# Reworked start-up of the hybrid layer (gain broadcast through the PE, reordered first projection) and a shorter final-norm tail

A Trainium2 kernel in Tile, reviewed for correctness before it was run.

## The reference

~~~python
import jax, jax.numpy as jnp
from jax import lax
import numpy as np
D_MODEL = 1024
BATCH = 1
SEQ = 512
DEPTH = 1
N_META = 16
HGRN_DK = 128
HGRN_HEADS = D_MODEL // HGRN_DK
HGRN_DV = D_MODEL // HGRN_HEADS
HGRN_WIDTH = HGRN_HEADS * HGRN_DK
CHUNK = 64
POOL_WINDOWS = (2, 4, 8, 16)
POOL_GROUPS = len(POOL_WINDOWS)
POOL_GROUP_DIM = 128
POOL_WIDTH = POOL_GROUPS * POOL_GROUP_DIM
D_FF = -(-8 * D_MODEL // (3 * 256)) * 256
EPS = 1e-6
SPLIT_SIZES = (HGRN_WIDTH, HGRN_WIDTH, HGRN_HEADS * HGRN_DV, HGRN_HEADS * HGRN_DV,
               POOL_WIDTH, D_MODEL, D_MODEL)
SPLIT_POINTS = tuple(int(v) for v in np.cumsum(SPLIT_SIZES)[:-1])
IN_WIDTH = int(sum(SPLIT_SIZES))
kernel_name = "hgrn2_pool_gated_hybrid"
def rmsnorm(x, g):
    xf = x.astype(jnp.float32)
    y = xf * lax.rsqrt(jnp.mean(xf * xf, axis=-1, keepdims=True) + EPS)
    return (y * g.astype(jnp.float32)).astype(x.dtype)
def hgrn2_chunked(q, k, v, log_f):
    B, L, H, DK = q.shape
    DV = v.shape[-1]
    nc = L // CHUNK
    def to_chunks(t):
        return t.reshape(B, nc, CHUNK, H, t.shape[-1]).transpose(1, 0, 3, 2, 4)
    qc, kc, vc, gc = to_chunks(q), to_chunks(k), to_chunks(v), to_chunks(log_f)
    causal = jnp.tril(jnp.ones((CHUNK, CHUNK), dtype=bool))[None, None, :, :, None]
    def step(S, inp):
        qi, ki, vi, gi = inp
        b = jnp.cumsum(gi, axis=2)
        b_last = b[:, :, -1:, :]
        o_inter = jnp.einsum('bhtd,bhde->bhte', qi * jnp.exp(b), S)
        diff = b[:, :, :, None, :] - b[:, :, None, :, :]
        decay = jnp.exp(jnp.where(causal, diff, -jnp.inf))
        scores = jnp.einsum('bhtd,bhsd,bhtsd->bhts', qi, ki, decay)
        o_intra = jnp.einsum('bhts,bhse->bhte', scores, vi)
        S_new = (jnp.exp(b_last)[:, :, 0, :, None] * S
                 + jnp.einsum('bhsd,bhse->bhde', ki * jnp.exp(b_last - b), vi))
        return S_new, o_inter + o_intra
    S0 = jnp.zeros((B, H, DK, DV), dtype=jnp.float32)
    _, o = lax.scan(step, S0, (qc, kc, vc, gc))
    return o.transpose(1, 0, 3, 2, 4).reshape(B, L, H, DV)
def causal_multiscale_pool(u):
    B, L, _ = u.shape
    uf = u.astype(jnp.float32).reshape(B, L, POOL_GROUPS, POOL_GROUP_DIM)
    cs = jnp.cumsum(uf, axis=1)
    pos = jnp.arange(1, L + 1, dtype=jnp.float32)
    outs = []
    for gi, w in enumerate(POOL_WINDOWS):
        c = cs[:, :, gi]
        shifted = jnp.pad(c, ((0, 0), (w, 0), (0, 0)))[:, :L]
        cnt = jnp.minimum(pos, float(w))[None, :, None]
        outs.append((c - shifted) / cnt - uf[:, :, gi])
    return jnp.stack(outs, axis=2)
def setup_inputs(seed: int = 0) -> dict:
    key = jax.random.key(seed)
    ks = jax.random.split(key, 17)
    f32 = jnp.float32
    def w(k, shape, fan_in):
        return jax.random.normal(k, shape, f32) * (fan_in ** -0.5)
    def gain(k, shape):
        return 1.0 + 0.02 * jax.random.normal(k, shape, f32)
    return {
        "x": jax.random.normal(ks[0], (BATCH, SEQ, D_MODEL), f32),
        "meta_tokens": jax.random.normal(ks[1], (N_META, D_MODEL), f32),
        "norm_mix_g": gain(ks[2], (DEPTH, D_MODEL)),
        "w_in": w(ks[3], (DEPTH, D_MODEL, IN_WIDTH), D_MODEL),
        "lb_raw": 0.5 * jax.random.normal(ks[4], (DEPTH + 1, HGRN_WIDTH), f32),
        "hgrn_norm_g": gain(ks[5], (DEPTH, HGRN_DV)),
        "pool_w": w(ks[6], (DEPTH, POOL_GROUPS, POOL_GROUP_DIM, POOL_GROUP_DIM), POOL_GROUP_DIM),
        "pool_scale": gain(ks[7], (DEPTH, POOL_WIDTH)),
        "w_branch_a": w(ks[8], (DEPTH, HGRN_HEADS * HGRN_DV, D_MODEL), HGRN_HEADS * HGRN_DV),
        "w_branch_b": w(ks[9], (DEPTH, POOL_WIDTH, D_MODEL), POOL_WIDTH),
        "w_out": w(ks[10], (DEPTH, D_MODEL, D_MODEL), D_MODEL),
        "norm_ffn_g": gain(ks[11], (DEPTH, D_MODEL)),
        "w_ffn_gate": w(ks[12], (DEPTH, D_MODEL, D_FF), D_MODEL),
        "w_ffn_up": w(ks[13], (DEPTH, D_MODEL, D_FF), D_MODEL),
        "w_ffn_down": w(ks[14], (DEPTH, D_FF, D_MODEL), D_FF),
        "norm_final_g": gain(ks[15], (D_MODEL,)),
    }
def reference(x, meta_tokens, norm_mix_g, w_in, lb_raw, hgrn_norm_g, pool_w, pool_scale,
              w_branch_a, w_branch_b, w_out, norm_ffn_g, w_ffn_gate, w_ffn_up, w_ffn_down,
              norm_final_g):
    f32 = jnp.float32
    B = x.shape[0]
    meta = jnp.broadcast_to(meta_tokens[None].astype(x.dtype), (B, N_META, D_MODEL))
    h = jnp.concatenate([meta, x], axis=1)
    L = h.shape[1]
    pad = CHUNK - N_META
    lb_all = jnp.cumsum(jax.nn.softmax(lb_raw.astype(f32), axis=0), axis=0)
    def front_pad_heads(t):
        return jnp.pad(t, ((0, 0), (pad, 0), (0, 0))).reshape(B, pad + L, HGRN_HEADS, -1)
    for l in range(DEPTH):
        n = rmsnorm(h, norm_mix_g[l])
        proj = n @ w_in[l]
        zq, zf, zi, zog, zpool, zga, zgb = jnp.split(proj, SPLIT_POINTS, axis=-1)
        lb = lb_all[l]
        q = jax.nn.silu(zq.astype(f32))
        f = lb + (1.0 - lb) * jax.nn.sigmoid(zf.astype(f32))
        k = 1.0 - f
        log_f = jnp.log(f)
        v = zi.astype(f32)
        o = hgrn2_chunked(front_pad_heads(q), front_pad_heads(k),
                          front_pad_heads(v), front_pad_heads(log_f))[:, pad:]
        o = rmsnorm(o, hgrn_norm_g[l]).reshape(B, L, HGRN_HEADS * HGRN_DV)
        y_a = (o * jax.nn.silu(zog.astype(f32))).astype(h.dtype)
        pooled = causal_multiscale_pool(zpool)
        y_b = jnp.einsum('blgc,gcd->blgd', pooled, pool_w[l].astype(f32)).reshape(B, L, POOL_WIDTH)
        y_b = (y_b * pool_scale[l].astype(f32)).astype(h.dtype)
        merged = (jax.nn.sigmoid(zga) * (y_a @ w_branch_a[l])
                  + jax.nn.sigmoid(zgb) * (y_b @ w_branch_b[l]))
        h = h + merged @ w_out[l]
        n2 = rmsnorm(h, norm_ffn_g[l])
        h = h + (jax.nn.silu(n2 @ w_ffn_gate[l]) * (n2 @ w_ffn_up[l])) @ w_ffn_down[l]
    return rmsnorm(h, norm_final_g)[:, N_META:]
_drawn_inputs = setup_inputs
def setup_inputs(seed=0):
    import zlib
    import numpy as np
    out = dict(_drawn_inputs(seed))
    spreads = {}
    factors = {'meta_tokens': 2.872,
     'norm_mix_g': 4.128,
     'lb_raw': 3.059,
     'hgrn_norm_g': 23.577,
     'pool_scale': 22.086,
     'norm_ffn_g': 15.952,
     'norm_final_g': 8.171}
    for name, (base, spread) in spreads.items():
        noise = np.random.default_rng([zlib.crc32(name.encode()), seed]).standard_normal(out[name].shape)
        drawn = base * np.exp(spread * noise) if base else spread * noise
        out[name] = __import__('jax').numpy.asarray(drawn.astype(out[name].dtype))
    for name, factor in factors.items():
        out[name] = (out[name] * factor).astype(out[name].dtype)
    return out
~~~

## The kernel before

This version passed the check below.

~~~python
from contextlib import ExitStack
import concourse.bass as bass
import concourse.tile as tile
from concourse import mybir
from concourse.masks import make_identity
from concourse._compat import with_exitstack
F32 = mybir.dt.float32
F32R = mybir.dt.float32r
I32 = mybir.dt.int32
AF = mybir.ActivationFunctionType
ALU = mybir.AluOpType
AX = mybir.AxisListType
P = 128
D = 1024
T = 512
NM = 16
TT = T + NM
KT = D // P
NH = 8
NG = 4
NC = T // P
POOL = 512
DFF = 2816
NF = DFF // P
EPS = 1e-6
O_Q, O_F, O_I, O_OG, O_P, O_GA, O_GB = 0, 1024, 2048, 3072, 4096, 4608, 5632
def f32(ap):
    return ap.bitcast(F32)
@with_exitstack
def hybrid_layer(ctx: ExitStack, tc: tile.TileContext, x, meta_tokens, norm_mix_g, w_in, lb_raw,
                 hgrn_norm_g, pool_w, pool_scale, w_branch_a, w_branch_b, w_out, norm_ffn_g,
                 w_ffn_gate, w_ffn_up, w_ffn_down, norm_final_g, out):
    nc = tc.nc
    cst = ctx.enter_context(tc.tile_pool(name="cst", bufs=1))
    wp = ctx.enter_context(tc.tile_pool(name="wp", bufs=3))
    big = ctx.enter_context(tc.tile_pool(name="big", bufs=1))
    g4 = ctx.enter_context(tc.tile_pool(name="g4", bufs=22))
    sm = ctx.enter_context(tc.tile_pool(name="sm", bufs=2))
    psm = ctx.enter_context(tc.tile_pool(name="psm", bufs=5, space=bass.MemoryType.PSUM))
    psh = ctx.enter_context(tc.tile_pool(name="psh", bufs=3, space=bass.MemoryType.PSUM))
    w_in = w_in[0]
    w_branch_a, w_branch_b, w_out = w_branch_a[0], w_branch_b[0], w_out[0]
    w_ffn_gate, w_ffn_up, w_ffn_down = w_ffn_gate[0], w_ffn_up[0], w_ffn_down[0]
    def g4t(name, dt=F32, shape=(P, 1024)):
        return g4.tile(list(shape), dt, tag="g4", name=name)
    def t5(name, cols=T):
        return sm.tile([P, TT], F32, tag="t5", name=name, bufs=8)[:, 0:cols]
    def bank(pool, name):
        return pool.tile([P, 512], F32, tag=pool.name, name=name)
    xt = []
    for c in range(NC):
        t = g4t(f"x{c}")
        xt.append(t)
    xm = g4t("xm")
    gmb = g4t("gmb")
    prow = cst.tile([32, P], F32, name="prow")
    pw = cst.tile([P, 4, P], F32, name="pw")
    def load_x(c):
        nc.sync.dma_start(xt[c], x[0, c * P:(c + 1) * P, :])
    ident = cst.tile([P, P], F32, name="ident")
    make_identity(nc, ident)
    mhalf = cst.tile([P, 4], F32, name="mhalf")
    nc.gpsimd.memset(mhalf, -0.5)
    mask = cst.tile([P, 7, 64], F32, name="mask")
    maski = mask.bitcast(I32)
    def keep(m, nb, h, step, lo, hi):
        m = m.rearrange("p (b h) -> p b h", h=h)
        nc.gpsimd.affine_select(out=m, in_=m, compare_op=ALU.is_ge, fill=0.0, base=-lo,
                                pattern=[[-step, nb], [0, h]], channel_multiplier=1)
        nc.gpsimd.affine_select(out=m, in_=m, compare_op=ALU.is_ge, fill=0.0, base=hi,
                                pattern=[[step, nb], [0, h]], channel_multiplier=-1)
    def make_masks():
        nc.gpsimd.memset(mask, 1.0)
        keep(mask[:, 0, :], 64, 1, 2, 0, 0)
        keep(mask[:, 1, :], 64, 1, 2, 0, 0)
        keep(mask[:, 2, :], 64, 1, 2, 1, 1)
        for li, h in enumerate((2, 4, 8, 16)):
            keep(mask[:, 3 + li, :], 64 // h, h, 2 * h, 0, h - 1)
    class Weights:
        def __init__(self):
            self.src, self.raw, self.parts, self.used = [], [], [], 0
        def add(self, src, kt, cols):
            self.src.append((src, kt, cols))
        def load(self, n):
            while len(self.raw) < min(n, len(self.src)):
                i = len(self.raw)
                src, kt, cols = self.src[i]
                raw = wp.tile([P, kt, cols], F32, tag="wr", name=f"wr{i}")
                nc.sync.dma_start(raw, src.rearrange("(k p) c -> p k c", p=P))
                self.raw.append(raw)
        def split(self, n):
            n = min(n, len(self.src))
            self.load(n)
            while len(self.parts) < n:
                self.high()
                self.low()
        def high(self):
            i = len(self.parts)
            _, kt, cols = self.src[i]
            h = wp.tile([P, kt, cols], F32R, tag="wh", name=f"wh{i}")
            nc.scalar.copy(out=h, in_=self.raw[i])
            self.parts.append([h])
        def low(self, eng=nc.vector):
            i = len(self.parts) - 1
            _, kt, cols = self.src[i]
            l = wp.tile([P, kt, cols], F32R, tag="wl", name=f"wl{i}")
            eng.tensor_sub(l, self.raw[i], f32(self.parts[i][0]))
            self.parts[i].append(l)
        def get(self, ahead=1):
            i = self.used
            self.used += 1
            self.split(i + 1 + ahead)
            self.load(i + 3 + ahead)
            return self.parts[i]
    W = Weights()
    def add_rows(w, rows, c0, cols, kn):
        for r in range(0, rows, kn * P):
            W.add(w[r:r + kn * P, c0:c0 + cols], kn, cols)
    def mm3(ps, sh, sl, mh, ml, first=True, last=True):
        nc.tensor.matmul(ps, sh, mh, start=first, stop=False)
        nc.tensor.matmul(ps, sh, ml, start=False, stop=False)
        nc.tensor.matmul(ps, sl, mh, start=False, stop=last)
    def rstd_of(ss, n, dim, name, rows=P):
        r = sm.tile([P, 4], F32, tag="rstd", name=name, bufs=6)
        nc.gpsimd.tensor_scalar(out=r[:rows, :n], in0=ss[:rows], scalar1=1.0 / dim, scalar2=EPS,
                                op0=ALU.mult, op1=ALU.add)
        nc.gpsimd.tensor_tensor(out=r[:rows, :n], in0=r[:rows, :n], in1=mhalf[:rows, :n], op=ALU.pow)
        return r
    def add_branch_b(j):
        add_rows(w_in, D, O_GB + j * 256, 256, 4)
        add_rows(w_branch_b, POOL, j * 256, 256, 4)
    def add_group(g):
        for o in (O_F, O_I, O_Q):
            add_rows(w_in, D, o + g * 256, 256, 4)
    add_group(0)
    for j in range(2):
        add_rows(w_in, D, O_P + j * 256, 256, 4)
    add_group(1)
    add_branch_b(0)
    add_branch_b(1)
    add_group(2)
    add_branch_b(2)
    add_group(3)
    add_branch_b(3)
    for j in range(4):
        add_rows(w_in, D, O_OG + j * 256, 256, 4)
    for j in range(4):
        add_rows(w_in, D, O_GA + j * 256, 256, 4)
        add_rows(w_branch_a, D, j * 256, 256, 4)
    for half in range(2):
        add_rows(w_out, D, half * 512, 512, 2)
    for j in range(NF // 2):
        add_rows(w_ffn_gate, D, j * 256, 256, 4)
        add_rows(w_ffn_up, D, j * 256, 256, 4)
    for half in range(2):
        add_rows(w_ffn_down, DFF, half * 512, 512, 2)
    nTh = big.tile([P, KT, TT], F32R, tag="bigA", name="nTh")
    nTl = big.tile([P, KT, TT], F32R, tag="bigB", name="nTl")
    def squares(src, rows, name):
        sq = g4t(f"sq_{name}")
        ss = sm.tile([P, 1], F32, tag="ss", name=f"ss_{name}", bufs=4)
        nc.scalar.activation(sq[:rows], src[:rows], AF.Square, accum_out=ss[:rows])
        return rstd_of(ss, 1, D, f"r_{name}", rows)
    def scale_rows(src, r, rows, gb, name):
        n = g4t(f"n_{name}")
        for q in range(2):
            qs = slice(q * 512, (q + 1) * 512)
            nc.vector.scalar_tensor_tensor(out=n[:rows, qs], in0=src[:rows, qs], scalar=r[:rows, 0:1],
                                           in1=gb[:rows, qs], op0=ALU.mult, op1=ALU.mult)
        return n
    def norm_rows(src, rows, gb, name):
        return scale_rows(src, squares(src, rows, name), rows, gb, name)
    def transposes(n, rows, name, q, pool=psh):
        ps = bank(pool, f"tp_{name}{q}")
        for j in range(4):
            k = 4 * q + j
            nc.tensor.transpose(ps[:, j * P:j * P + rows], n[:rows, k * P:(k + 1) * P],
                                ident[:rows, :rows])
        return ps.rearrange("p (k t) -> p k t", t=P)[:, :, :rows]
    def high_part(v, rows, th, col, q):
        nc.scalar.copy(out=th[:, 4 * q:4 * q + 4, col:col + rows], in_=v)
    def low_part(v, rows, th, tl, col, q):
        nc.vector.tensor_sub(tl[:, 4 * q:4 * q + 4, col:col + rows], v,
                             f32(th[:, 4 * q:4 * q + 4, col:col + rows]))
    def to_feature_major(n, rows, th, tl, col, name):
        for q in range(2):
            v = transposes(n, rows, name, q)
            high_part(v, rows, th, col, q)
            low_part(v, rows, th, tl, col, q)
    load_x(0)
    nc.sync.dma_start(gmb, norm_mix_g[0].partition_broadcast(P))
    load_x(1)
    W.load(1)
    nc.sync.dma_start(prow[0:16], lb_raw.rearrange("l (h p) -> (l h) p", p=P))
    nc.sync.dma_start(prow[16:20], pool_scale.rearrange("l (h p) -> (l h) p", p=P))
    nc.sync.dma_start(prow[20:21], hgrn_norm_g)
    nc.sync.dma_start(prow[21:29], norm_mix_g.rearrange("l (h p) -> (l h) p", p=P))
    load_x(2)
    W.load(2)
    nc.sync.dma_start(xm[:NM], meta_tokens)
    load_x(3)
    W.load(3)
    nc.sync.dma_start(pw, pool_w[0].rearrange("g c d -> c g d"))
    par = cst.tile([P, 29], F32, name="par")
    lmx = cst.tile([P, 8], F32, name="lmx")
    le = cst.tile([P, 16], F32, name="le")
    lb = cst.tile([P, 8], F32, name="lb")
    oml = cst.tile([P, 8], F32, name="oml")
    pscale = par[:, 16:20]
    hgain = par[:, 20:21]
    def load_parameters():
        pps = bank(psm, "pps")
        nc.tensor.transpose(pps[:, 0:29], prow[0:29, :], ident[0:29, 0:29])
        nc.vector.tensor_copy(par, pps[:, 0:29])
    def parameters():
        nc.vector.tensor_tensor(lmx, par[:, 0:8], par[:, 8:16], ALU.max)
        nc.vector.tensor_sub(le[:, 0:8], par[:, 0:8], lmx)
        nc.vector.tensor_sub(le[:, 8:16], par[:, 8:16], lmx)
        nc.scalar.activation(le, le, AF.Exp)
        nc.vector.tensor_add(oml, le[:, 0:8], le[:, 8:16])
        nc.vector.reciprocal(oml, oml)
        nc.vector.tensor_mul(lb, le[:, 0:8], oml)
        nc.vector.tensor_scalar(out=oml, in0=lb, scalar1=-1.0, scalar2=1.0, op0=ALU.mult, op1=ALU.add)
    NT = lambda k: (nTh[:, k, :], nTl[:, k, :])
    def pair(hs, ls):
        def f(k):
            ts = slice((k % 2) * T, (k % 2 + 1) * T)
            return hs[k // 2][:, ts], ls[k // 2][:, ts]
        return f
    def product(name, mov, nk, done, cuts=((0, T),)):
        pss = [[bank(psm, f"pj_{name}{j}{i}")[:, 0:b - a] for i, (a, b) in enumerate(cuts)] for j in range(2)]
        for k0 in range(0, nk, 4):
            wh, wl = W.get()
            for j in range(2):
                js = slice(j * P, (j + 1) * P)
                for k in range(4):
                    mh, ml = mov(k0 + k)
                    for ps, (a, b) in zip(pss[j], cuts):
                        mm3(ps, wh[:, k, js], wl[:, k, js], mh[:, a:b], ml[:, a:b],
                            k0 + k == 0, k0 + k == nk - 1)
                    yield
                if k0 + 4 == nk:
                    done(j, pss[j])
    CUT = 256
    METAS = ((0, CUT), (CUT, TT))
    oT = [None] * NG
    grp = [None] * NG
    def load_group(g, first=False):
        F, kk, qq = g4t(f"F{g}"), g4t(f"k{g}"), g4t(f"q{g}")
        Fm = sm.tile([P, 2, NM], F32, tag="Fm", name=f"Fm{g}")
        km = sm.tile([P, 2, NM], F32, tag="km", name=f"km{g}")
        vt = big.tile([P, D], F32, tag=f"tok{g}", name=f"v{g}")
        vm = sm.tile([NM, 2 * P], F32, tag="vm", name=f"vm{g}")
        grp[g] = F, kk, qq, Fm, km, vt, vm
        def f_done(hh, ps):
            hd = 2 * g + hh
            p0, p1 = ps
            fv = F[:, hh * T:(hh + 1) * T]
            nc.scalar.activation(fv[:, 0:CUT], p0, AF.Sigmoid)
            nc.scalar.activation(fv[:, CUT:T], p1[:, 0:T - CUT], AF.Sigmoid)
            nc.scalar.activation(Fm[:, hh, :], p1[:, T - CUT:TT - CUT], AF.Sigmoid)
            for t, o in ((fv, kk[:, hh * T:(hh + 1) * T]), (Fm[:, hh, :], km[:, hh, :])):
                nc.vector.tensor_scalar(out=t, in0=t, scalar1=oml[:, hd:hd + 1],
                                        scalar2=lb[:, hd:hd + 1], op0=ALU.mult, op1=ALU.add)
                nc.vector.tensor_scalar(out=o, in0=t, scalar1=-1.0, scalar2=1.0,
                                        op0=ALU.mult, op1=ALU.add)
        if first:
            yield from first_product(f_done)
        else:
            yield from product(f"f{g}", NT, KT, f_done, METAS)
        vT = []
        def v_done(hh, ps):
            t = t5(f"vT{g}{hh}", TT)
            nc.scalar.copy(out=t[:, 0:CUT], in_=ps[0])
            nc.scalar.copy(out=t[:, CUT:TT], in_=ps[1])
            vT.append(t)
        yield from product(f"v{g}", NT, KT, v_done, METAS)
        def q_done(hh, ps):
            sg = t5(f"sgq{g}{hh}")
            nc.scalar.activation(sg, ps[0], AF.Sigmoid)
            nc.vector.tensor_mul(qq[:, hh * T:(hh + 1) * T], ps[0], sg)
        for i, _ in enumerate(product(f"q{g}", NT, KT, q_done)):
            yield
            if i in (4, 5):
                pt = bank(psh, f"pvt{g}{i}")
                for c2 in range(2):
                    for hh in range(2):
                        c = 2 * (i - 4) + c2
                        nc.tensor.transpose(pt[:, c2 * 256 + hh * P:c2 * 256 + (hh + 1) * P],
                                            vT[hh][:, c * P:(c + 1) * P], ident)
                nc.scalar.copy(out=vt[:, (i - 4) * 512:(i - 3) * 512], in_=pt)
            elif i == 6:
                pt = bank(psh, f"pvm{g}")
                for hh in range(2):
                    nc.tensor.transpose(pt[:NM, hh * P:(hh + 1) * P], vT[hh][:, T:TT], ident)
                nc.vector.tensor_copy(vm, pt[:NM, 0:2 * P])
    def first_product(done):
        pss = [[bank(psm, f"pj_f0{j}{i}")[:, 0:b - a] for i, (a, b) in enumerate(METAS)] for j in range(2)]
        order = {mybir.EngineType.PE, mybir.EngineType.Activation, mybir.EngineType.DVE, mybir.EngineType.Pool}
        mk = tc.manual_schedule(engines=order)
        mk.__enter__()
        warm = bank(psh, "warm")
        for i in range(30):
            nc.tensor.transpose(warm[:, 0:P], ident, ident)
        def hl(v, rows, col, q):
            high_part(v, rows, nTh, col, q)
            low_part(v, rows, nTh, nTl, col, q)
        def part(i, b, passes=range(3)):
            a, e = METAS[i]
            h, l = W.parts[b]
            for p in passes:
                for j in range(2):
                    js = slice(j * P, (j + 1) * P)
                    for k in range(4):
                        mh, ml = NT(4 * b + k)
                        nc.tensor.matmul(pss[j][i], (h, l, h)[p][:, k, js], (mh, mh, ml)[p][:, a:e],
                                         start=b == 0 and p == 0 and k == 0, stop=b == 1 and p == 2 and k == 3)
        r0 = squares(xt[0], P, "x0")
        r1 = squares(xt[1], P, "x1")
        n0 = scale_rows(xt[0], r0, P, gmb, "x0")
        v00 = transposes(n0, P, "x0", 0)
        v01 = transposes(n0, P, "x0", 1)
        high_part(v00, P, nTh, 0, 0)
        high_part(v01, P, nTh, 0, 1)
        n1 = scale_rows(xt[1], r1, P, gmb, "x1")
        low_part(v00, P, nTh, nTl, 0, 0)
        low_part(v01, P, nTh, nTl, 0, 1)
        W.high()
        W.low(nc.gpsimd)
        hl(transposes(n1, P, "x1", 0), P, P, 0)
        hl(transposes(n1, P, "x1", 1), P, P, 1)
        r2 = squares(xt[2], P, "x2")
        load_parameters()
        part(0, 0)
        W.high()
        W.low()
        n2_ = scale_rows(xt[2], r2, P, gmb, "x2")
        r3 = squares(xt[3], P, "x3")
        rm = squares(xm, NM, "m")
        part(0, 1, (0, 1))
        n3 = scale_rows(xt[3], r3, P, gmb, "x3")
        nm_ = g4t("n_m")
        nc.vector.tensor_scalar(out=nm_[:NM], in0=xm[:NM], scalar1=rm[:NM, 0:1], scalar2=None, op0=ALU.mult)
        v20 = transposes(n2_, P, "x2", 0)
        v21 = transposes(n2_, P, "x2", 1)
        high_part(v20, P, nTh, 2 * P, 0)
        high_part(v21, P, nTh, 2 * P, 1)
        part(0, 1, (2,))
        mt = g4t("mt")[:, 0:KT * NM].rearrange("p (k t) -> p k t", t=NM)
        tm = bank(psh, "tp_m").rearrange("p (k t) -> p k t", t=NM)[:, 0:KT, :]
        for k in range(KT):
            nc.tensor.transpose(tm[:, k, :], nm_[:NM, k * P:(k + 1) * P], ident[:NM, :NM])
        nc.vector.tensor_tensor(mt, tm, par[:, 21:29].unsqueeze(2).to_broadcast([P, KT, NM]), ALU.mult)
        nc.scalar.copy(out=nTh[:, :, T:TT], in_=mt)
        low_part(v20, P, nTh, nTl, 2 * P, 0)
        low_part(v21, P, nTh, nTl, 2 * P, 1)
        hl(transposes(n3, P, "x3", 0), P, 3 * P, 0)
        hl(transposes(n3, P, "x3", 1), P, 3 * P, 1)
        nc.vector.tensor_sub(nTl[:, :, T:TT], mt, f32(nTh[:, :, T:TT]))
        parameters()
        W.high()
        W.low()
        part(1, 0)
        part(1, 1)
        W.used = 2
        W.load(5)
        for j in range(2):
            done(j, pss[j])
        make_masks()
        mk.__exit__(None, None, None)
        yield
    def halves(ap, h):
        v = ap.rearrange("p (b two h) -> p b two h", two=2, h=h)
        return v[:, :, 0, :], v[:, :, 1, :]
    def totals(t, h, n, out):
        a, b = halves(t, 1)
        nc.vector.tensor_mul(out, a[:, :, 0], b[:, :, 0])
    def widen(t, h, k, q=None):
        a, b = halves(t, 1)
        if q is not None:
            q1 = halves(q, h)[1]
            nc.vector.tensor_tensor(q1, q1, a.to_broadcast(list(q1.shape)), ALU.mult)
        k0 = halves(k, h)[0]
        nc.vector.tensor_tensor(k0, k0, b.to_broadcast(list(k0.shape)), ALU.mult)
    def hgrn(g):
        F, kk, qq, Fm, km, vt, vm = grp[g]
        scT, Q, tt = g4t(f"scT{g}"), g4t(f"Q{g}"), g4t(f"tt{g}")
        tot = {1: F}
        off = 0
        for h in (2, 4, 8, 16, 32, 64, 128):
            tot[h] = tt[:, off:off + 1024 // h]
            off += 1024 // h
        nc.vector.tensor_mul(Q, qq, F)
        M1, M2 = g4t(f"M1{g}").rearrange("p (i c) -> p i c", c=P), g4t(f"M2{g}").rearrange("p (i c) -> p i c", c=P)
        qe, qo = halves(qq, 1)
        per = lambda ap: ap.rearrange("p (i b) h -> p i b h", i=8)
        nc.scalar.copy(out=M1[:, :, 0:64], in_=per(qe)[:, :, :, 0])
        nc.scalar.copy(out=M1[:, :, 64:P], in_=per(halves(Q, 1)[1])[:, :, :, 0])
        nc.scalar.copy(out=M2[:, :, 0:64], in_=per(qo)[:, :, :, 0])
        totals(F, 1, 1024, tot[2])
        kmf = km.rearrange("p a m -> p (a m)")
        tm = Fm.rearrange("p a m -> p (a m)")
        for h in (1, 2, 4, 8):
            widen(tm, h, kmf)
            if h < 8:
                t2 = sm.tile([P, 16 // h], F32, tag="tm", name=f"tm{g}_{h}")
                totals(tm, h, 32 // h, t2)
                tm = t2
        yield
        sc4 = scT.rearrange("p (i c) -> p i c", c=P)
        for h in (1, 2, 4, 8, 16, 32, 64):
            Mx = {1: M1, 2: M2}.get(h)
            if Mx is not None:
                pss = [bank(psh, f"psc{g}_{h}{i}") for i in range(2)]
                for i in range(8):
                    nc.tensor.matmul(pss[i // 4][:, (i % 4) * P:(i % 4 + 1) * P], kk[:, i * P:(i + 1) * P],
                                     Mx[:, i, :], start=True, stop=True)
            elif h <= 16:
                ps = bank(psh, f"psc{g}_{h}")
                q1 = halves(Q, h)[1].rearrange("p (i b) h -> p i b h", i=8)
                for i in range(8):
                    nc.tensor.matmul(ps[:, i * 64:(i + 1) * 64], kk[:, i * P:(i + 1) * P], q1[:, i],
                                     start=True, stop=True)
            else:
                ps = bank(psh, f"psc{g}_{h}")
                for i in range(8):
                    for b in range(0, P, 2 * h):
                        o = i * P + b
                        nc.tensor.matmul(ps[b:b + h, i * h:(i + 1) * h], kk[:, o:o + h],
                                         Q[:, o + h:o + 2 * h], start=True, stop=True)
            if h == 4:
                pk = bank(psh, f"pkm{g}")
                for hh in range(2):
                    nc.tensor.transpose(pk[:NM, hh * P:(hh + 1) * P], km[:, hh, :], ident)
                kmT = sm.tile([NM, 2 * P], F32, tag="kmT", name=f"kmT{g}", bufs=1)
                nc.vector.tensor_copy(kmT, pk[:NM, 0:2 * P])
            if h == 16:
                pS = bank(psh, f"pS{g}")
                for hh in range(2):
                    hs = slice(hh * P, (hh + 1) * P)
                    nc.tensor.matmul(pS[:, hs], kmT[:, hs], vm[:, hs], start=True, stop=True)
                S = sm.tile([P, 2 * P], F32, tag="S", name=f"S{g}_0", bufs=5)
                nc.vector.tensor_copy(S, pS[:, 0:2 * P])
                Ss = [S]
            widen(tot[h], h, kk, Q)
            if h > 1:
                totals(tot[h], h, 1024 // h, tot[2 * h])
            if h == 1:
                nc.scalar.copy(out=M2[:, :, 64:P].rearrange("p i (b h) -> p i b h", h=2), in_=per(halves(Q, 2)[1]))
                for i in range(2):
                    nc.vector.tensor_tensor(
                        sc4[:, 4 * i:4 * i + 4, :].rearrange("p i (b two) -> p i two b", two=2),
                        pss[i].rearrange("p (i two b) -> p i two b", i=4, two=2),
                        mask[:, 0:2, :].unsqueeze(1).to_broadcast([P, 4, 2, 64]), ALU.mult)
            elif h == 2:
                for i in range(2):
                    o = sc4[:, 4 * i:4 * i + 4, :]
                    v = pss[i].rearrange("p (i two b) -> p i two b", i=4, two=2)
                    nc.vector.copy_predicated(
                        o.rearrange("p i (b two) -> p i b two", two=2)[:, :, :, 1],
                        maski[:, 2, :].unsqueeze(1).to_broadcast([P, 4, 64]), v[:, :, 0, :])
                    nc.vector.copy_predicated(
                        o.rearrange("p i (b two h) -> p i b two h", two=2, h=2)[:, :, :, 1, :],
                        maski[:, 3, :].rearrange("p (b h) -> p b h", h=2).unsqueeze(1).to_broadcast([P, 4, 32, 2]),
                        v[:, :, 1, :].rearrange("p i (b h) -> p i b h", h=2))
            elif h <= 16:
                li = {4: 4, 8: 5, 16: 6}[h]
                nc.vector.copy_predicated(
                    sc4.rearrange("p i (b two h) -> p i b two h", two=2, h=h)[:, :, :, 1, :],
                    maski[:, li, :].rearrange("p (b h) -> p b h", h=h).unsqueeze(1).to_broadcast([P, 8, 64 // h, h]),
                    ps.rearrange("p (i b h) -> p i b h", i=8, h=h))
            else:
                for b in range(0, P, 2 * h):
                    nc.scalar.copy(out=sc4[b:b + h, :, b + h:b + 2 * h],
                                   in_=ps[b:b + h, 0:8 * h].rearrange("p (i c) -> p i c", i=8))
            yield
        khT = g4t(f"khT{g}")
        pt = [bank(psh, f"pkt{g}_{i}") for i in range(2)]
        for c in range(3):
            for hh in range(2):
                nc.tensor.transpose(pt[c // 2][:, (c % 2) * 256 + hh * P:(c % 2) * 256 + (hh + 1) * P],
                                    kk[:, hh * T + c * P:hh * T + (c + 1) * P], ident)
        nc.scalar.copy(out=khT[:, 0:512], in_=pt[0])
        nc.scalar.copy(out=khT[:, 512:768], in_=pt[1][:, 0:256])
        yield
        pU = [bank(psh, f"pU{g}_{i}") for i in range(2)]
        for c in range(3):
            for hh in range(2):
                nc.tensor.matmul(pU[c // 2][:, (c % 2) * 256 + hh * P:(c % 2) * 256 + (hh + 1) * P],
                                 khT[:, c * 256 + hh * P:c * 256 + (hh + 1) * P],
                                 vt[:, c * 256 + hh * P:c * 256 + (hh + 1) * P], start=True, stop=True)
        for c in range(3):
            S2 = sm.tile([P, 2 * P], F32, tag="S", name=f"S{g}_{c + 1}", bufs=5)
            for hh in range(2):
                hs = slice(hh * P, (hh + 1) * P)
                e = hh * 4 + c
                nc.vector.scalar_tensor_tensor(
                    out=S2[:, hs], in0=Ss[c][:, hs], scalar=tot[128][:, e:e + 1],
                    in1=pU[c // 2][:, (c % 2) * 256 + hh * P:(c % 2) * 256 + (hh + 1) * P],
                    op0=ALU.mult, op1=ALU.add)
            Ss.append(S2)
        yield
        on = g4t(f"on{g}")
        for cp in range(2):
            po = bank(psh, f"po{g}_{cp}")
            for c2 in range(2):
                c = 2 * cp + c2
                for hh in range(2):
                    dst = po[:, c2 * 256 + hh * P:c2 * 256 + (hh + 1) * P]
                    ts = slice(hh * T + c * P, hh * T + (c + 1) * P)
                    nc.tensor.matmul(dst, Q[:, ts], Ss[c][:, hh * P:(hh + 1) * P], start=True, stop=False)
                    nc.tensor.matmul(dst, scT[:, ts], vt[:, c * 256 + hh * P:c * 256 + (hh + 1) * P],
                                     start=False, stop=True)
            sq = t5(f"osq{g}_{cp}")
            nc.scalar.activation(sq, po, AF.Square)
            ss = sm.tile([P, 4], F32, tag="oss", name=f"oss{g}_{cp}")
            nc.vector.reduce_sum(ss, sq.rearrange("p (i e) -> p i e", e=P), axis=AX.X)
            r = rstd_of(ss, 4, P, f"or{g}_{cp}")
            nc.vector.tensor_tensor(on[:, cp * 512:(cp + 1) * 512].rearrange("p (i e) -> p i e", e=P),
                                    po.rearrange("p (i e) -> p i e", e=P),
                                    r[:, 0:4].unsqueeze(2).to_broadcast([P, 4, P]), ALU.mult)
        yield
        og = g4t(f"oT{g}")
        for hh in range(2):
            pt = bank(psh, f"pot{g}_{hh}")
            for c in range(4):
                nc.tensor.transpose(pt[:, c * P:(c + 1) * P], on[:, c * 256 + hh * P:c * 256 + (hh + 1) * P], ident)
            nc.scalar.activation(og[:, hh * T:(hh + 1) * T], pt, AF.Copy, scale=hgain)
        oT[g] = og
    ybh, ybl, mB = [None] * 2, [None] * 2, [None] * 4
    pls = [None] * 4
    def pool_sums(i):
        def p_done(j, ps):
            g = 2 * i + j
            win = 2 << g
            p0, p1 = ps
            u = t5(f"u{g}", TT)
            nc.scalar.copy(out=u[:, NM:NM + CUT], in_=p0)
            nc.scalar.copy(out=u[:, NM + CUT:TT], in_=p1[:, 0:T - CUT])
            nc.scalar.copy(out=u[:, 0:NM], in_=p1[:, T - CUT:TT - CUT])
            s, lo = u, 0
            for e in range(g + 1):
                st = 1 << e
                lo2 = lo + st if e < g else NM
                s2 = t5(f"us{g}_{e}", TT)
                nc.vector.tensor_add(s2[:, lo2:TT], s[:, lo2:TT], s[:, lo2 - st:TT - st])
                s, lo = s2, lo2
            pl = t5(f"pl{g}")
            nc.vector.scalar_tensor_tensor(out=pl, in0=s[:, NM:TT], scalar=1.0 / win, in1=u[:, NM:TT],
                                           op0=ALU.mult, op1=ALU.subtract)
            pls[g] = pl
        yield from product(f"p{i}", NT, KT, p_done, METAS)
    def pool_mix(i):
        ybh[i], ybl[i] = g4t(f"ybh{i}", F32R), g4t(f"ybl{i}", F32R)
        for j in range(2):
            g = 2 * i + j
            py = bank(psm, f"py{g}")
            nc.tensor.matmul(py, pw[:, g, :], pls[g], start=True, stop=True)
            yh = ybh[i][:, j * T:(j + 1) * T]
            nc.scalar.activation(yh, py, AF.Copy, scale=pscale[:, g:g + 1])
            nc.vector.scalar_tensor_tensor(out=ybl[i][:, j * T:(j + 1) * T], in0=py,
                                           scalar=pscale[:, g:g + 1], in1=f32(yh),
                                           op0=ALU.mult, op1=ALU.subtract)
            yield
    def gates(name):
        sgs = []
        def done(i, ps):
            sg = t5(f"sg{name}{i}")
            nc.scalar.activation(sg, ps[0], AF.Sigmoid)
            sgs.append(sg)
        return sgs, done
    def branch_b(j):
        sgs, done = gates(f"b{j}")
        yield from product(f"gb{j}", NT, KT, done)
        mB[j] = g4t(f"mB{j}")
        yield from product(f"b{j}", pair(ybh, ybl), 4, lambda i, ps: nc.vector.tensor_mul(
            mB[j][:, i * T:(i + 1) * T], ps[0], sgs[i]))
    yah, yal = [None] * 4, [None] * 4
    def gate_a(j):
        yah[j], yal[j] = g4t(f"yah{j}", F32R), g4t(f"yal{j}", F32R)
        def done(i, ps):
            sg, ya = t5(f"sgo{j}{i}"), t5(f"ya{j}{i}")
            ts = slice(i * T, (i + 1) * T)
            nc.scalar.activation(sg, ps[0], AF.Sigmoid)
            nc.vector.tensor_mul(ya, ps[0], sg)
            nc.vector.tensor_mul(ya, ya, oT[j][:, ts])
            nc.scalar.copy(out=yah[j][:, ts], in_=ya)
            nc.vector.tensor_sub(yal[j][:, ts], ya, f32(yah[j][:, ts]))
        yield from product(f"og{j}", NT, KT, done)
    def chain(*gens):
        for s in gens:
            yield from s
    def run(gen):
        for _ in gen:
            pass
    def weave(a, b, n):
        for _ in a:
            for _ in range(n):
                next(b, None)
        run(b)
    run(load_group(0, True))
    weave(hgrn(0), chain(pool_sums(0), pool_sums(1), pool_mix(0), load_group(1)), 7)
    weave(hgrn(1), chain(pool_mix(1), branch_b(0), branch_b(1), load_group(2)), 9)
    weave(hgrn(2), chain(branch_b(2), load_group(3)), 6)
    weave(hgrn(3), chain(branch_b(3), gate_a(0), gate_a(1), gate_a(2)), 6)
    run(gate_a(3))
    mh, ml = [None] * 4, [None] * 4
    def merge(j):
        sgs, done = gates(f"a{j}")
        yield from product(f"ga{j}", NT, KT, done)
        mh[j], ml[j] = g4t(f"mh{j}", F32R), g4t(f"ml{j}", F32R)
        def a_done(i, ps):
            ts = slice(i * T, (i + 1) * T)
            m = t5(f"m{j}{i}")
            nc.vector.tensor_mul(m, ps[0], sgs[i])
            nc.vector.tensor_add(m, m, mB[j][:, ts])
            nc.scalar.copy(out=mh[j][:, ts], in_=m)
            nc.vector.tensor_sub(ml[j][:, ts], m, f32(mh[j][:, ts]))
        yield from product(f"a{j}", pair(yah, yal), KT, a_done)
    for j in range(4):
        run(merge(j))
    def token_major(nk, st, evac, name, together=3, cut=False):
        nb = nk // 2
        for half in range(2):
            halved = cut and half == 1
            ps = [bank(psm, f"p{name}{half}_{c}") for c in range(NC)]
            p2 = bank(psh, f"p{name}_h") if halved else None
            def part(c, b, w, ends=None):
                if ends is None and halved and c == NC - 1:
                    part(c, b, w, (0, 256))
                    part(c, b, w, (256, 512))
                    return
                a, e = ends or (0, 512)
                pt = (p2 if a > 0 else ps[c])[:, 0:e - a]
                for k in range(2):
                    kk = 2 * b + k
                    sh, sl = st(kk)
                    cs = slice(c * P, (c + 1) * P)
                    first, last = kk == 0, kk == nk - 1
                    nc.tensor.matmul(pt, sh[:, cs], w[0][:, k, a:e], start=first, stop=False)
                    nc.tensor.matmul(pt, sh[:, cs], w[1][:, k, a:e], start=False, stop=False)
                    nc.tensor.matmul(pt, sl[:, cs], w[0][:, k, a:e], start=False, stop=last)
            nl = together if half == 1 else 1
            for b in range(nb - nl):
                w = W.get()
                for c in range(NC):
                    part(c, b, w)
            ws = [W.get(min(1, nl - 1 - i)) for i in range(nl)]
            for c in range(NC):
                if halved and c == NC - 1:
                    for a, pt in ((0, ps[c]), (256, p2)):
                        for i in range(nl):
                            part(c, nb - nl + i, ws[i], (a, a + 256))
                        evac(half, c, pt, a, a + 256)
                    break
                for i in range(nl):
                    part(c, nb - nl + i, ws[i])
                evac(half, c, ps[c])
    h1, xr = [], []
    for c in range(NC):
        t = g4t(f"xr{c}")
        nc.sync.dma_start(t, x[0, c * P:(c + 1) * P, :])
        xr.append(t)
        h1.append(big.tile([P, D], F32, tag=f"tok{c}", name=f"h1_{c}"))
    gfb = g4t("gfb")
    nc.sync.dma_start(gfb, norm_ffn_g[0].partition_broadcast(P))
    n2h = big.tile([P, KT, TT], F32R, tag="bigA", name="n2h")
    n2l = big.tile([P, KT, TT], F32R, tag="bigB", name="n2l")
    n2 = [None] * NC
    def ev_out(half, c, ps):
        hs = slice(half * 512, (half + 1) * 512)
        nc.vector.tensor_add(h1[c][:, hs], ps, xr[c][:, hs])
        if half == 1:
            n2[c] = norm_rows(h1[c], P, gfb, f"h{c}")
            if c > 0:
                to_feature_major(n2[c - 1], P, n2h, n2l, (c - 1) * P, f"h{c - 1}")
    token_major(KT, pair(mh, ml), ev_out, "o")
    N2 = lambda k: (n2h[:, k, :], n2l[:, k, :])
    hidh, hidl = [], []
    for j in range(NF // 2):
        sgs = []
        def g_done(i, ps):
            sg = t5(f"sf{j}{i}")
            nc.scalar.activation(sg, ps[0], AF.Silu)
            sgs.append(sg)
        if j == 0:
            ws = [W.get(1 - i) for i in range(2)]
            pss = [bank(psm, f"pj_fg0{i}") for i in range(2)]
            for a in (0, 256):
                if a:
                    to_feature_major(n2[3], P, n2h, n2l, 3 * P, "h3")
                for i in range(2):
                    for k in range(KT):
                        w, cs = ws[k // 4], slice(i * P, (i + 1) * P)
                        mv, lv = N2(k)
                        mm3(pss[i][:, a:a + 256], w[0][:, k % 4, cs], w[1][:, k % 4, cs],
                            mv[:, a:a + 256], lv[:, a:a + 256], k == 0, k == KT - 1)
            for i in range(2):
                g_done(i, [pss[i]])
        else:
            run(product(f"fg{j}", N2, KT, g_done))
        hidh.append(g4t(f"hidh{j}", F32R))
        hidl.append(g4t(f"hidl{j}", F32R))
        def u_done(i, ps):
            ts = slice(i * T, (i + 1) * T)
            hv = t5(f"hv{j}{i}")
            nc.vector.tensor_mul(hv, ps[0], sgs[i])
            nc.scalar.copy(out=hidh[j][:, ts], in_=hv)
            nc.vector.tensor_sub(hidl[j][:, ts], hv, f32(hidh[j][:, ts]))
        run(product(f"fu{j}", N2, KT, u_done))
    gnb = big.tile([P, D], F32, tag="bigA", name="gnb")
    nc.sync.dma_start(gnb, norm_final_g.partition_broadcast(P))
    fss = [cst.tile([P, 3], F32, name=f"fss{c}") for c in range(NC)]
    def finish(c, i):
        ss = sm.tile([P, 1], F32, tag="ss", name=f"fs{c}", bufs=4)
        nc.vector.tensor_add(ss, fss[c][:, 0:1], fss[c][:, i:i + 1])
        r = rstd_of(ss, 1, D, f"fr{c}")
        for q in range(2):
            qs = slice(q * 512, (q + 1) * 512)
            if q == 0 and c == NC - 1:
                nc.scalar.activation(h1[c][:, qs], h1[c][:, qs], AF.Copy, scale=r[:, 0:1])
            else:
                nc.vector.scalar_tensor_tensor(out=h1[c][:, qs], in0=h1[c][:, qs], scalar=r[:, 0:1],
                                               in1=gnb[:, qs], op0=ALU.mult, op1=ALU.mult)
            nc.sync.dma_start(out[0, c * P:(c + 1) * P, qs], h1[c][:, qs])
    def ev_down(half, c, ps, a=0, e=512):
        hs = slice(half * 512 + a, half * 512 + e)
        nc.vector.tensor_add(h1[c][:, hs], ps[:, 0:e - a], h1[c][:, hs])
        sq = t5(f"fsq{half}{c}{a}", e - a)
        i = 0 if half == 0 else 1 if a == 0 else 2
        nc.scalar.activation(sq, h1[c][:, hs], AF.Square, accum_out=fss[c][:, i:i + 1])
        if half == 0:
            if c == NC - 1:
                nc.vector.tensor_mul(h1[c][:, 0:512], h1[c][:, 0:512], gnb[:, 0:512])
        elif c < NC - 2:
            finish(c, 1)
        elif c == NC - 1 and a == 0:
            finish(c - 1, 1)
            nc.vector.tensor_add(fss[c][:, 0:1], fss[c][:, 0:1], fss[c][:, 1:2])
        elif c == NC - 1:
            finish(c, 2)
    token_major(NF, pair(hidh, hidl), ev_down, "d", cut=True)
_INS = ['x', 'meta_tokens', 'norm_mix_g', 'w_in', 'lb_raw', 'hgrn_norm_g', 'pool_w', 'pool_scale',
        'w_branch_a', 'w_branch_b', 'w_out', 'norm_ffn_g', 'w_ffn_gate', 'w_ffn_up', 'w_ffn_down',
        'norm_final_g']
_OUTS = [((1, 512, 1024), 'float32')]
def kernel(**inputs):
    import numpy as _np
    import concourse.bacc as _bacc
    import concourse.tile as _tile
    from concourse import mybir as _mybir
    from concourse.bass_utils import run_bass_kernel_spmd as _run
    nc = _bacc.Bacc("TRN2", target_bir_lowering=False, num_devices=1)
    arrays, args = {}, []
    for name in _INS:
        a = _np.ascontiguousarray(inputs[name])
        arrays[f"in_{name}_dram"] = a
        args.append(nc.dram_tensor(f"in_{name}_dram", a.shape, _mybir.dt.from_np(a.dtype), kind="ExternalInput").ap())
    for i, (shape, dtype) in enumerate(_OUTS):
        dt = _mybir.dt.from_np(_np.dtype(dtype))
        args.append(nc.dram_tensor(f"out_{i}_dram", shape, dt, kind="ExternalOutput").ap())
    with _tile.TileContext(nc) as tc:
        hybrid_layer(tc, *args)
    r = _run(nc, [arrays], core_ids=[0])
    got = tuple(r.results[0][f"out_{i}_dram"] for i in range(len(_OUTS)))
    return got[0]
~~~

## The change

The start-up no longer waits for a 128-partition broadcast DMA of the mix-norm gain. It loads one row, broadcasts it with a K=1 matmul against ones, and copies the result out of PSUM, with fewer warm-up transposes. Inside the manually ordered block, transposes, high/low splits and weight splits are interleaved again so that PE, ScalarE and VectorE wait less on each other, and the meta transposes move to the other PSUM pool. In the final norm, the 1/1024 factor goes into the Square's scale and EPS is added after the first half, so `finish` needs one Pool operation fewer.

~~~diff
--- before.py
+++ after.py
@@ -53,8 +53,11 @@
         xt.append(t)
     xm = g4t("xm")
     gmb = g4t("gmb")
     prow = cst.tile([32, P], F32, name="prow")
+    grow = g4t("grow")[0:1, :]
+    ones1 = cst.tile([1, P], F32, name="ones1")
+    nc.vector.memset(ones1, 1.0)
     pw = cst.tile([P, 4, P], F32, name="pw")
     def load_x(c):
         nc.sync.dma_start(xt[c], x[0, c * P:(c + 1) * P, :])
     ident = cst.tile([P, P], F32, name="ident")
@@ -186,10 +189,10 @@
         for q in range(2):
             v = transposes(n, rows, name, q)
             high_part(v, rows, th, col, q)
             low_part(v, rows, th, tl, col, q)
+    nc.sync.dma_start(grow, norm_mix_g)
     load_x(0)
-    nc.sync.dma_start(gmb, norm_mix_g[0].partition_broadcast(P))
     load_x(1)
     W.load(1)
     nc.sync.dma_start(prow[0:16], lb_raw.rearrange("l (h p) -> (l h) p", p=P))
     nc.sync.dma_start(prow[16:20], pool_scale.rearrange("l (h p) -> (l h) p", p=P))
@@ -299,9 +302,14 @@
         order = {mybir.EngineType.PE, mybir.EngineType.Activation, mybir.EngineType.DVE, mybir.EngineType.Pool}
         mk = tc.manual_schedule(engines=order)
         mk.__enter__()
         warm = bank(psh, "warm")
-        for i in range(30):
+        for i in range(8):
+            nc.tensor.transpose(warm[:, 0:P], ident, ident)
+        gps = [bank(psh, f"gps{q}") for q in range(2)]
+        for q in range(2):
+            nc.tensor.matmul(gps[q], ones1, grow[:, q * 512:(q + 1) * 512], start=True, stop=True)
+        for i in range(4):
             nc.tensor.transpose(warm[:, 0:P], ident, ident)
         def hl(v, rows, col, q):
             high_part(v, rows, nTh, col, q)
             low_part(v, rows, nTh, nTl, col, q)
@@ -316,51 +324,62 @@
                         nc.tensor.matmul(pss[j][i], (h, l, h)[p][:, k, js], (mh, mh, ml)[p][:, a:e],
                                          start=b == 0 and p == 0 and k == 0, stop=b == 1 and p == 2 and k == 3)
         r0 = squares(xt[0], P, "x0")
         r1 = squares(xt[1], P, "x1")
+        for q in range(2):
+            nc.vector.tensor_copy(gmb[:, q * 512:(q + 1) * 512], gps[q])
         n0 = scale_rows(xt[0], r0, P, gmb, "x0")
         v00 = transposes(n0, P, "x0", 0)
         v01 = transposes(n0, P, "x0", 1)
         high_part(v00, P, nTh, 0, 0)
         high_part(v01, P, nTh, 0, 1)
         n1 = scale_rows(xt[1], r1, P, gmb, "x1")
+        W.high()
         low_part(v00, P, nTh, nTl, 0, 0)
         low_part(v01, P, nTh, nTl, 0, 1)
-        W.high()
-        W.low(nc.gpsimd)
-        hl(transposes(n1, P, "x1", 0), P, P, 0)
-        hl(transposes(n1, P, "x1", 1), P, P, 1)
+        v10 = transposes(n1, P, "x1", 0)
+        high_part(v10, P, nTh, P, 0)
+        v11 = transposes(n1, P, "x1", 1)
+        high_part(v11, P, nTh, P, 1)
+        W.low()
+        low_part(v10, P, nTh, nTl, P, 0)
+        low_part(v11, P, nTh, nTl, P, 1)
         r2 = squares(xt[2], P, "x2")
         load_parameters()
         part(0, 0)
         W.high()
+        n2_ = scale_rows(xt[2], r2, P, gmb, "x2")
         W.low()
-        n2_ = scale_rows(xt[2], r2, P, gmb, "x2")
         r3 = squares(xt[3], P, "x3")
         rm = squares(xm, NM, "m")
-        part(0, 1, (0, 1))
+        part(0, 1, (0,))
+        v20 = transposes(n2_, P, "x2", 0)
+        v21 = transposes(n2_, P, "x2", 1)
+        part(0, 1, (1,))
         n3 = scale_rows(xt[3], r3, P, gmb, "x3")
         nm_ = g4t("n_m")
         nc.vector.tensor_scalar(out=nm_[:NM], in0=xm[:NM], scalar1=rm[:NM, 0:1], scalar2=None, op0=ALU.mult)
-        v20 = transposes(n2_, P, "x2", 0)
-        v21 = transposes(n2_, P, "x2", 1)
         high_part(v20, P, nTh, 2 * P, 0)
         high_part(v21, P, nTh, 2 * P, 1)
         part(0, 1, (2,))
         mt = g4t("mt")[:, 0:KT * NM].rearrange("p (k t) -> p k t", t=NM)
-        tm = bank(psh, "tp_m").rearrange("p (k t) -> p k t", t=NM)[:, 0:KT, :]
+        v30 = transposes(n3, P, "x3", 0)
+        tm = bank(psm, "tp_m").rearrange("p (k t) -> p k t", t=NM)[:, 0:KT, :]
         for k in range(KT):
             nc.tensor.transpose(tm[:, k, :], nm_[:NM, k * P:(k + 1) * P], ident[:NM, :NM])
+        v31 = transposes(n3, P, "x3", 1)
         nc.vector.tensor_tensor(mt, tm, par[:, 21:29].unsqueeze(2).to_broadcast([P, KT, NM]), ALU.mult)
+        high_part(v30, P, nTh, 3 * P, 0)
         nc.scalar.copy(out=nTh[:, :, T:TT], in_=mt)
+        high_part(v31, P, nTh, 3 * P, 1)
         low_part(v20, P, nTh, nTl, 2 * P, 0)
         low_part(v21, P, nTh, nTl, 2 * P, 1)
-        hl(transposes(n3, P, "x3", 0), P, 3 * P, 0)
-        hl(transposes(n3, P, "x3", 1), P, 3 * P, 1)
         nc.vector.tensor_sub(nTl[:, :, T:TT], mt, f32(nTh[:, :, T:TT]))
-        parameters()
+        low_part(v30, P, nTh, nTl, 3 * P, 0)
+        low_part(v31, P, nTh, nTl, 3 * P, 1)
         W.high()
         W.low()
+        parameters()
         part(1, 0)
         part(1, 1)
         W.used = 2
         W.load(5)
@@ -713,9 +732,10 @@
     fss = [cst.tile([P, 3], F32, name=f"fss{c}") for c in range(NC)]
     def finish(c, i):
         ss = sm.tile([P, 1], F32, tag="ss", name=f"fs{c}", bufs=4)
         nc.vector.tensor_add(ss, fss[c][:, 0:1], fss[c][:, i:i + 1])
-        r = rstd_of(ss, 1, D, f"fr{c}")
+        r = sm.tile([P, 4], F32, tag="rstd", name=f"fr{c}", bufs=6)
+        nc.gpsimd.tensor_tensor(out=r[:, 0:1], in0=ss, in1=mhalf[:, 0:1], op=ALU.pow)
         for q in range(2):
             qs = slice(q * 512, (q + 1) * 512)
             if q == 0 and c == NC - 1:
                 nc.scalar.activation(h1[c][:, qs], h1[c][:, qs], AF.Copy, scale=r[:, 0:1])
@@ -727,10 +747,11 @@
         hs = slice(half * 512 + a, half * 512 + e)
         nc.vector.tensor_add(h1[c][:, hs], ps[:, 0:e - a], h1[c][:, hs])
         sq = t5(f"fsq{half}{c}{a}", e - a)
         i = 0 if half == 0 else 1 if a == 0 else 2
-        nc.scalar.activation(sq, h1[c][:, hs], AF.Square, accum_out=fss[c][:, i:i + 1])
+        nc.scalar.activation(sq, h1[c][:, hs], AF.Square, scale=1.0 / 32, accum_out=fss[c][:, i:i + 1])
         if half == 0:
+            nc.gpsimd.tensor_scalar(out=fss[c][:, 0:1], in0=fss[c][:, 0:1], scalar1=EPS, scalar2=None, op0=ALU.add)
             if c == NC - 1:
                 nc.vector.tensor_mul(h1[c][:, 0:512], h1[c][:, 0:512], gnb[:, 0:512])
         elif c < NC - 2:
             finish(c, 1)
~~~

## The check

The check is the build for the chip, then a run in the instruction-level simulator with its race detector on. The run must end, and the outputs must be finite and agree with the reference within bounds. The ways it can end:

A. it passes
B. a data race: two accesses to the same memory (SBUF, PSUM or DRAM) that nothing orders, a PSUM bank conflict among them
C. a semaphore race: a wait that different increments can meet, or an increment or clear that is not ordered with a wait and can change what the wait sees
D. deadlock or hang: instructions wait on each other for ever, whether the build finds the cycle, the simulator stops, or the run times out
E. NaN or inf turns up in an output or on the way
F. wrong values: finite, but they differ from the reference by more than the check allows
G. a read of memory that was never written or still holds another tile's data, or an access out of bounds
H. the build refuses the kernel: no space, an operand or instruction that the hardware rules do not allow, or a check of the builder such as low-precision accumulation
I. the chip stops the program with an error

## The review, before the run

**PSUM slots in `psh` (3 banks), the main risk.** First writes in code order are warm, gps0, gps1, v00, v01, v10, v11, v20, v21, v30, v31.
- Warm's bank comes free after the last four warm transposes, which are on the same engine.
- The gps banks come free once `nc.vector.tensor_copy(gmb[...], gps[q])` has read them, and v00, v01 and v10 take these three banks.
- v11 needs `low_part(v00)`, v20 needs `low_part(v01)`, v21 needs `low_part(v10)` and v30 needs `low_part(v11)`. All four are emitted earlier.
- v31 needs v20's bank, and `low_part(v20, ...)` is written after `v31 = transposes(n3, P, "x3", 1)`. This is the only backward slot edge.

**Is the v31 edge a cycle?**
- On VectorE, `low_part(v20)` sits behind n3, nm_ and the `mt` product.
- `mt` needs the `tm` transposes, which precede v31 on PE, and `par`, which was copied long before.
- `low_part(v20)` also needs `high_part(v20)`, which precedes everything on ScalarE that waits for v31.
- Nothing ahead of `low_part(v20)` needs v31, so the chain drains with each engine in its own order.
- It would lock only if `manual_schedule` imposed one order across all four engines. The `engines=` set reads as per-engine order.
- Leaving `tm` in `psh` would have been a real cycle: v20, v21 and v30 hold all three banks, and `mt` precedes `low_part(v20)`. The move to `psm` removes it.

**`psm` (5 banks).** First writes are pps, pss00, pss10, tm, pss01, pss11. pps is free after the `par` copy, so five banks suffice. `tm` never shares a bank with an open accumulation group.

**Accumulation.** `part(0, 1, (0,))`, `(1,)` and `(2,)` still run passes 0, 1, 2 once each. Start occurs only at b=0, p=0, k=0 and stop at b=1, p=2, k=3. The transposes between them go to other banks.

**Data order.**
- `part(0, 0)` follows both halves of x0 and x1, high and low, and `W.low()` for block 0.
- `part(0, 1, (0,))` follows `W.low()` for block 1, so `h, l = W.parts[b]` unpacks.
- `part(1, ...)` follows x2, x3 and meta, high and low.
- `parameters()` still precedes `done`, which reads `oml` and `lb`.

**Gain broadcast.** `ones1` is [1,128], set before use. `grow` is row 0 of a g4 tile, and only that row is written and read. The output is 128×512 fp32, exactly one bank, by two matmuls. Both halves of `gmb` are copied before `scale_rows` reads it. The meta path still takes its gain from `par`.

**Space.** `grow` brings the g4 tiles written by the end of the start-up to about 18, plus F, k and q, within 22 even without any release. It is dead after two matmuls, so later peaks are unchanged. `ones1` adds 512 B per partition. The total is about 209 KB (decimal) against roughly 213 KB usable (the Trainium skill's SBUF page gives about 208 KiB).

**Final norm.**
- `scale=1.0 / 32` makes Square give x²/1024 exactly, so the sums are parts of the mean.
- EPS is added to column 0 once per chunk, in the half-0 branch.
- Chunks 0 to 2 use col0+col1. Chunk 3 folds col1 into col0 and then adds col2.
- `pow` with -0.5 therefore sees mean + EPS exactly once. Only `r[:, 0:1]` is written and read.
- Pool touches only SBUF here. Tile orders the ScalarE, Pool and VectorE accesses to `fss`.

**Races.** ScalarE's high part and VectorE's low part read the same bank, but the low part depends on the high part's output. There are no hand-written semaphores.

Least trusted place: the v31 bank wait inside the manually ordered block.

A 84%, B 2%, C 1%, D 7%, E 1%, F 2%, G 1%, H 2%, I 0%.

Forecast: A

## The result

The version passed the check. It also gave the right result on a Trainium2 chip.

## Which parts matter

Each of these was run through the same check:

- the change without its part at lines 717 to 733 (from `r = rstd_of(ss, 1, D, f"fr{c}")`) of the kernel before: passed the check

## Why

The run without the lines 717 to 733 part keeps the old final norm and the new start-up, and it passed. The full change passed as well. So the new start-up holds alone and together with the new tail. No run shown splits the start-up further, so the reasons below are read from the code.

**The three `psh` banks.** In order of first write the tiles are warm, gps0, gps1, v00, v01, v10, v11, v20, v21, v30, v31, and from v11 on each takes the bank of the tile three places earlier. Every reader that frees a bank is written before the tile that needs it, with one exception. `v31 = transposes(n3, P, "x3", 1)` needs v20's bank, and `low_part(v20, P, nTh, nTl, 2 * P, 0)` is written after it.

The waiter is on PE and the holder's last reader is on VectorE. Ahead of that reader on VectorE stand n3, `nm_` and the `mt` product. `mt` needs the `tm` transposes, which precede v31 on PE. The reader also needs `high_part(v20, ...)`, which is early on ScalarE. Nothing ahead of it needs v31, so PE waits for a while and then goes on. The kernel before had no such backward wait here, because there both x2 low parts were written before the x3 transposes.

**The move of `tm`.** `tm = bank(psm, "tp_m")` is what keeps this free of a cycle. With `tm` left in `psh`, it would be first written after v30 and would need v20's bank. The `mt` product reads `tm`, and it stands before `low_part(v20, ...)` on VectorE. PE would wait for VectorE, and VectorE for PE (not run).

**The five `psm` banks.** The first writes are pps, the two banks of `part(0, ...)`, `tm`, and the two banks of `part(1, ...)`: six tiles in five banks. The sixth takes the bank of pps, which `nc.vector.tensor_copy(par, pps[:, 0:29])` finished reading much earlier.

**Split accumulation.** Passes 0, 1 and 2 of block 1 still run once each, in order. The transposes between them write other banks. That matters because a start clears the written-bits of the whole bank over the quadrants it writes (the Trainium skill's page on PSUM).

**The gain.** Each `gps` matmul writes 512 fp32 columns, exactly one bank. Both copies into `gmb` precede `n0 = scale_rows(...)` on VectorE. A copy of only one half would leave `scale_rows` reading unwritten bytes of `gmb` (not run).

**Space.** `grow` is a g4 tile; it brings the g4 tiles written by the end of the normalisation to eighteen, against 22 slots, and it is dead after two matmuls. As a tile of its own in `cst` it would have cost 4,096 bytes per partition for good, about the whole estimated margin (not run).

**Final norm.** `scale=1.0 / 32` is a power of two, so Square gives x²/1024 and the column sums add up to the mean. EPS enters column 0 once, under `if half == 0:`. Keeping `rstd_of` in `finish` beside the new scale would divide by 1024 twice and make the output about 32 times too large (not run).

The evidence does not settle how `manual_schedule` orders the four engines among themselves. The pass is consistent with a separate order per engine. It also does not show whether the change is faster.

## On a chip

The chip run reported above gave the right result, which covers the values, including the gain broadcast through a K=1 fp32 matmul. What stays open is speed: nothing shown times the shorter warm-up or the move of block 0's low split from Pool to VectorE.

## The review in hindsight

The forecast was right. The deciding step was listing the first writes of `psh` and finding the one backward edge, v31 on v20's bank. It then walked VectorE and ScalarE up to `low_part(v20, ...)` to see that nothing there needs v31. Naming the cycle that `tm` in `psh` would have made explains why that one-word pool change belongs to the reorder.

One premise was not closed by the code: "The `engines=` set reads as per-engine order." Nothing printed defines `manual_schedule`. The earlier version's pass could not support the premise either, since it had no backward bank wait there. The review kept 7% for a deadlock on that account, which fits how much was unproved.

The final-norm paragraph followed each chunk's columns and placed EPS once, and the passes agree with it. The pass alone would hardly have proved that point, because an EPS of 1e-6 counted twice would probably stay within the bounds.

## What to carry to other kernels

When transposes and evacuations are interleaved again in a hand-ordered block, list the first writes of each PSUM tag and mark every tile whose bank is freed by an instruction written later. For each such backward wait, follow the freeing instruction's engine from its front and check that neither that instruction nor anything ahead of it depends, directly or through another engine, on the waiting tile or on an instruction queued behind the wait on the waiting engine. Such a wait can be harmless, as here, and moving one tile to another pool can be what keeps it so. When a norm's scale moves into the Square, check that the old division is gone and that EPS is added once on each path.
